# A change to a kernel

A Trainium2 kernel in raw Bass. Each change is traced through the code before it is run; then its result is given, and at the end why.

## The inputs

From the reference program:

~~~python
D_MODEL = 1024
BATCH = 1
SEQ = 1024
DEPTH = 1
N_META = 16
GRID_W = 64
BRANCH_W = D_MODEL // 2
D_MIX = 3 * BRANCH_W
NORM_EPS = 1e-6
NA_HD = 64
NA_HEADS = BRANCH_W // NA_HD
WIN_R = 8
WIN_C = 16
GLA_HEADS = 4
GLA_DV = BRANCH_W // GLA_HEADS
GLA_DK = GLA_DV // 2
GLA_KW = GLA_HEADS * GLA_DK
GLA_LR = 16
GLA_NORMALIZER = 16.0
GLA_CHUNK = 64
GLA_NORM_EPS = 1e-5
RW_N = 64
RW_HEADS = BRANCH_W // RW_N
RW_W_LORA = 64
RW_A_LORA = 64
RW_V_LORA = 32
RW_GN_EPS = 64e-5
CONV_W = 3
NA_COLS = 4 * BRANCH_W
GLA_COLS = 2 * GLA_KW + 2 * BRANCH_W + 2 * GLA_LR
RW_SHIFT_COLS = 3 * BRANCH_W + 2 * RW_W_LORA + 2 * RW_A_LORA
RW_COLS = RW_SHIFT_COLS + BRANCH_W
P_IN = NA_COLS + GLA_COLS + RW_COLS
_first_inputs = first_inputs
_narrow_inputs = first_inputs
DEPTH_2 = 2
N_MIXERS = 2
HEAD_DIM = 64
N_Q_HEADS = D_MODEL // HEAD_DIM
N_KV_HEADS = N_Q_HEADS // 4
GQA_GROUP = N_Q_HEADS // N_KV_HEADS
WINDOW = 128
BLOCK = 128
ROT_DIM = HEAD_DIM // 4
ROPE_THETA = 500000.0
def setup_inputs(seed=0):
    out = dict(first_inputs(seed))
    for name, value in second_inputs(seed + 1).items():
        if name != "x":
            out[name + "_2"] = value
    return out
def setup_inputs(seed=0):
    import zlib
    import numpy as np
    out = dict(_drawn_inputs(seed))
    spreads = {}
    factors = {'attn_sink_2': 64.0, 'lru_b_rgate_2': 55.421, 'lru_b_igate_2': 33.595}
    for name, (base, spread) in spreads.items():
        noise = np.random.default_rng([zlib.crc32(name.encode()), seed]).standard_normal(out[name].shape)
        drawn = base * np.exp(spread * noise) if base else spread * noise
        out[name] = __import__('jax').numpy.asarray(drawn.astype(out[name].dtype))
    for name, factor in factors.items():
        out[name] = (out[name] * factor).astype(out[name].dtype)
    return out
~~~

## The kernel

This version passes the check below. Parts that the changes do not touch are left out, as marked.

~~~python
from contextlib import ExitStack, contextmanager
import numpy as np
import concourse.bass as bass
from concourse import mybir
F32 = mybir.dt.float32
I32 = mybir.dt.int32
ALU = mybir.AluOpType
ACT = mybir.ActivationFunctionType
AX = mybir.AxisListType
P = 128
class Count:
    def __init__(self, core, name):
        self.sem = core.ctx.enter_context(core.nc.semaphore(name))
        self.n, self.core = 0, core
        core.counts.append(self)
    def mark(self):
        return self, self.n, self.core.epoch
class Line(Count):
    def __init__(self, core, name, eng, chained):
        super().__init__(core, name)
        self.eng, self.chained, self.seen = eng, chained, {}
    def after(self, *marks):
        for m in marks:
            if m is None:
                continue
            c, n, epoch = m.mark() if isinstance(m, Count) else m
            if epoch == self.core.epoch and n > self.seen.get(c, 0):
                self.eng.wait_ge(c.sem, n)
                self.seen[c] = n
    def start(self, marks):
        self.after(*marks)
        if self.chained:
            self.after(self)
    def done(self, ins):
        ins.then_inc(self.sem, 1)
        self.n += 1
        return self.mark()
class Elementwise(Line):
    def tt(self, out, a, b, op, after=()):
        self.start(after)
        return self.done(self.eng.tensor_tensor(out, a, b, op))
    def ts(self, out, a, s1, op0, s2=None, op1=None, after=()):
        self.start(after)
        if op1 is None:
            return self.done(self.eng.tensor_scalar(out, a, s1, None, op0))
        return self.done(self.eng.tensor_scalar(out, a, s1, s2, op0, op1))
    def stt(self, out, a, s, b, op0, op1, after=()):
        self.start(after)
        return self.done(self.eng.scalar_tensor_tensor(out, a, s, b, op0, op1))
    def copy(self, out, a, after=()):
        self.start(after)
        return self.done(self.eng.tensor_copy(out, a))
    def fill(self, out, value, after=()):
        self.start(after)
        return self.done(self.eng.memset(out, value))
    def recip(self, out, a, after=()):
        self.start(after)
        return self.done(self.eng.reciprocal(out, a))
    def reduce(self, out, a, op, after=()):
        self.start(after)
        return self.done(self.eng.tensor_reduce(out, a, AX.X, op))
    def scan(self, out, keep, add, after=()):
        self.start(after)
        return self.done(self.eng.tensor_tensor_scan(out, keep, add, 0.0, ALU.mult, ALU.add))
class Activations(Line):
    def act(self, out, a, func, bias=0.0, scale=1.0, accum=None, after=()):
        self.start(after)
        return self.done(self.eng.activation(out, a, func, bias=bias, scale=scale, accum_out=accum))
    def copy(self, out, a, after=()):
        return self.act(out, a, ACT.Copy, after=after)
class Products(Line):
    def mm(self, out, lhsT, rhs, start=True, stop=True, after=()):
        self.start(after)
        return self.done(self.eng.matmul(out, lhsT, rhs, start=start, stop=stop))
    def turn(self, out, a, ident, after=()):
        self.start(after)
        return self.done(self.eng.transpose(out, a, ident))
class Core:
    def __init__(self, nc, ctx):
        self.nc, self.ctx, self.counts, self.epoch = nc, ctx, [], 0
        self.V = Elementwise(self, "vector_done", nc.vector, True)
        self.G = Elementwise(self, "gpsimd_done", nc.gpsimd, True)
        self.A = Activations(self, "scalar_done", nc.scalar, True)
        self.T = Products(self, "tensor_done", nc.tensor, False)
        self.S = Line(self, "sync_done", nc.sync, False)
        self.lines = [self.V, self.G, self.A, self.T, self.S]
        self.loads, self.phases = {}, 0
    def dma(self, name, out, in_, after=(), line=None):
        line = line or self.S
        if name not in self.loads:
            self.loads[name] = Count(self, name)
        c = self.loads[name]
        line.after(*after)
        line.eng.dma_start(out, in_).then_inc(c.sem, 16)
        c.n += 16
        return c.mark()
    def barrier(self):
        self.S.after(*self.loads.values())
        self.nc.all_engine_barrier()
        used = [c for c in self.counts if c.n]
        for c in used:
            self.nc.sync.sem_clear(c.sem)
        self.nc.all_engine_barrier()
        self.epoch += 1
        for c in self.counts:
            c.n = 0
        for line in self.lines:
            line.seen = {}
    @contextmanager
    def loop(self, n):
        self.barrier()
        with self.nc.Fori(0, n) as i:
            yield i
            self.barrier()
def one(ap, i, dim=0):
    return ap[i] if dim == 0 else ap[:, i]
D = 1024
KD = D // P
SEQ = 1024
META = 16
CH = 64
X0 = CH
M0 = X0 - META
COLS = X0 + SEQ
NC = SEQ // CH
SPANS = [(M0, META), (X0, 512), (X0 + 512, 512)]
BW = 512
NA_COLS, GLA_COLS = 4 * BW, 3 * BW + 32
RW0 = NA_COLS + GLA_COLS
HALF = (slice(0, 64), slice(64, 128))
WIN_R, WIN_C = 8, 16
RPB_R, RPB_C = 2 * WIN_R - 1, 2 * WIN_C - 1
RPB_PAD = CH
NEG = -1e30
RB = 4
def sigmoid_of(k, out, x, bias=0.0, after=()):
    e = k.A.act(out, x, ACT.Exp, bias=bias, scale=-1.0, after=after)
    k.V.ts(out, out, 1.0, ALU.add, after=[e])
    return k.V.recip(out, out)
def constants(k, sb):
    G = k.G
    c = {}
    def mask(name, cols, conds):
        m = c[name] = sb(name, [P, cols], F32)
        G.fill(m[:, :], 1.0)
        for base, col, part in conds:
            G.start(())
            G.done(G.eng.affine_select(out=m[:, :], in_=m[:, :], compare_op=ALU.is_ge, fill=0.0, base=base,
                                       pattern=[[col, cols]], channel_multiplier=part))
# ... lines 150 to 162 left out
    m = c["halves"] = sb("halves", [P, P], F32)
# ... lines 164 to 166 left out
    return c
def rms_scale(k, st, x, rows, eps, dump, after=()):
    a = k.A.act(dump, x, ACT.Square, accum=st[0:rows, 0:1], after=after)
    k.V.ts(st[0:rows, 0:1], st[0:rows, 0:1], 1.0 / D, ALU.mult, eps, ALU.add, after=[a])
    a = k.A.act(st[0:rows, 0:1], st[0:rows, 0:1], ACT.Sqrt, after=[k.V])
    return k.V.recip(st[0:rows, 1:2], st[0:rows, 0:1], after=[a])
def block_one_norm(k, c, ps, io, hnT, sb):
    xt = sb("x_tile", [P, D], F32)
    dump = sb("squares", [P, D], F32)
    st = sb("norm_stats", [P, 2], F32)
    gcol = sb("norm_g_cols", [P, KD], F32)
    m = k.dma("norm_g_in", gcol[:, :], io["norm_g_cols"])
    k.G.fill(hnT[:, :, 0:M0], 0.0)
    def tile(src, rows, col):
        load = k.dma("x_in", xt[0:rows, :], src)
        r = rms_scale(k, st, xt[0:rows, :], rows, 1e-6, dump[0:rows, :], after=[load])
        k.V.ts(xt[0:rows, :], xt[0:rows, :], st[0:rows, 1:2], ALU.mult)
        k.T.after(k.V, k.G)
        for b in range(KD):
            t = k.T.turn(ps[b // 4][:, (b % 4) * P:(b % 4) * P + rows], xt[0:rows, b * P:(b + 1) * P],
                         c["ident"][0:rows, 0:rows])
        for half in range(2):
            src_ps = ps[half][:, 0:512].rearrange("p (b t) -> p b t", b=4)[:, :, 0:rows]
            g = gcol[:, 4 * half:4 * half + 4].unsqueeze(2).broadcast_to([P, 4, rows])
            k.V.tt(hnT[:, 4 * half:4 * half + 4, col], src_ps, g, ALU.mult, after=[t, m])
# ... lines 192 to 194 left out
class Projector:
    def __init__(self, k, ps, w_in, hnT, sb, ring):
        self.k, self.ps, self.hnT, self.ring, self.n = k, ps, hnT, ring, 0
        self.w = w_in[0].rearrange("(k p) c -> p k c", p=P)
        self.bufs = [sb(f"w_block{i}", [P, KD, P], F32) for i in range(ring)]
        self.used = [None] * ring
        self.evac = [None, None]
        self.side = 1
        self.loads = []
    def reset(self):
        self.used, self.evac, self.n, self.loads = [None] * self.ring, [None, None], 0, []
    def load(self, cols, width=P):
        b = self.n % self.ring
        self.n += 1
        mark = self.k.dma(f"w_in{b}", self.bufs[b][:, :, 0:width], self.w[:, :, cols], after=[self.used[b]])
        self.loads.append((b, mark, width))
    def part(self, half, cols):
        b = self.n % self.ring
        self.mark = self.k.dma(f"w_in{b}", self.bufs[b][:, :, half], self.w[:, :, cols], after=[self.used[b]])
    def whole(self):
        self.loads.append((self.n % self.ring, self.mark, P))
        self.n += 1
    def block(self, take, spans=SPANS):
        k = self.k
        b, mark, width = self.loads.pop(0)
# ... lines 220 to 228 left out
        got = []
# ... lines 230 to 232 left out
def silu_block(k, pr, out, tmp, off=X0):
    def take(j, col, n, z, m):
        s = slice(col - off, col - off + n)
        sigmoid_of(k, tmp[:, s], z, after=[m, k.V])
        return [k.V.tt(out[:, s], z, tmp[:, s], ALU.mult)]
    pr.block(take, SPANS[1:])
def copy_block(k, pr, out):
    def take(j, col, n, z, m):
        return [k.A.copy(out[0:z.shape[0], col:col + n], z, after=[m])]
    pr.block(take)
def attention_branch(k, c, ps, io, hnT, mix, sb):
    V, A, T, G = k.V, k.A, k.T, k.G
    NP = BW // P
# ... lines 246 to 252 left out
    bias = sb("na_bias", [P, BW // P * RPB_R, CH], F32)
# ... lines 254 to 259 left out
    st = sb("na_stats", [P, 4], F32)
# ... lines 261 to 263 left out
        for base, col, q in ((WIN_C // 2, 1, -1), (WIN_C // 2 - 1, -1, 1)):
# ... lines 265 to 269 left out
        for e, (base, q) in enumerate(((WIN_C // 2 - 1, -1), (-(CH - WIN_C // 2), 1))):
# ... lines 271 to 287 left out
    with k.loop(NP) as p:
# ... lines 289 to 304 left out
        A.copy(vm[:, :], ps[6][0:META, 0:P], after=[t])
        def grid_row(r, first, dr0):
            qs = bass.ds(r * CH + X0, CH)
            for h in HALF:
# ... lines 309 to 340 left out
def keep_masks(k, sb):
    keep = sb("keep", [P, 2, COLS], F32)
    k.G.fill(keep[:, :, :], 1.0)
    for d, at in ((0, 0), (1, CH - 1)):
        m = k.G.fill(keep[:, d, :].rearrange("p (c t) -> p c t", t=CH)[:, :, at:at + 1], 0.0)
    return keep, m
def chunk_sums(k, out, x, keep, d, after=()):
    V = k.V
    if d == 0:
        return V.scan(out[:, :], keep[:, 0, :], x[:, :], after=after)
    V.scan(out[:, 0:X0], keep[:, 0, 0:X0], x[:, 0:X0], after=after)
    back = slice(COLS - 1, X0 - 1, -1)
    return V.scan(out[:, back], keep[:, 1, back], x[:, back])
def chunk_ends(k, out, e, d):
    v = e[:, :].rearrange("p (c t) -> p c t", t=CH)
    if d == 0:
        return k.V.copy(out[:, :], v[:, :, CH - 1])
    k.V.copy(out[:, 0:1], v[:, 0:1, CH - 1])
    return k.V.copy(out[:, 1:], v[:, 1:, 0])
def both(*steps):
    steps = list(steps)
    while steps:
        for s in list(steps):
            if next(s, StopIteration) is StopIteration:
                steps.remove(s)
def spread(line, pair, src, n, after=()):
    for h in HALF:
        m = line.copy(pair[h, 0:n, h], src[h, :].rearrange("p (c t) -> p c t", t=CH), after=after)
    return m
def gla_branch(k, c, ps, io, hnT, mix, sb):
    V, A, T, G = k.V, k.A, k.T, k.G
    pr = Projector(k, ps, io["w_in"], hnT, sb, 4)
    keep, _ = keep_masks(k, sb)
# ... lines 374 to 401 left out
    base = NA_COLS
# ... lines 403 to 406 left out
    def chunks(d, n, first, seq, order):
        w, S = small[d], state[d]
        K = ps[4 * d:4 * d + 4]
# ... lines 410 to 455 left out
            def take(j, col, n, z, m, h=h):
                dst = vT[:, :, :, :].rearrange("p c h t -> p h c t")[:, h]
                if n < CH:
                    return [A.copy(dst[:, 0, M0:X0], z, after=[m])]
                return [A.copy(dst[:, col // CH:(col + n) // CH, :], z.rearrange("p (c t) -> p c t", t=CH), after=[m])]
# ... lines 461 to 501 left out
DECAY = float(np.exp(-0.5))
def rwkv_branch(k, c, ps, io, hnT, mix, sb):
    V, A, T, G = k.V, k.A, k.T, k.G
    pr = Projector(k, ps, io["w_in"], hnT, sb, 3)
    keep, _ = keep_masks(k, sb)
# ... lines 507 to 510 left out
    kt, bt, at, rt = ([full(f"{n}{d}") for d in range(2)] for n in ("kt", "bt", "at", "rt"))
# ... lines 512 to 546 left out
    def conv_block(out, blk):
        def take(j, col, n, z, m):
            return [A.copy(raw[:, 1 + col:1 + col + n], z, after=[m, V])]
        pr.block(take)
        s = slice(M0, COLS)
        tap = lambda i: conv[:, i, blk]
        V.ts(out[:, s], raw[:, 1 + M0:1 + COLS], tap(1), ALU.mult, after=[A, G])
        V.stt(out[:, s], raw[:, M0:COLS], tap(0), out[:, s], ALU.mult, ALU.add)
        V.stt(out[:, s], raw[:, 2 + M0:2 + COLS], tap(2), out[:, s], ALU.mult, ALU.add)
# ... lines 556 to 561 left out
    def chunks(d, n, first, seq, order):
        w, S = small[d], state[d]
        K = ps[4 * d:4 * d + 4]
# ... lines 565 to 582 left out
        less, more, upto = ("before", "after", "upto64") if forwards else ("after", "before", "from64")
# ... lines 584 to 593 left out
        for b, (src, dst) in enumerate((("a2", "aT"), ("b2", "bT"), ("k2", "kT"), ("v2", "vT"))):
            for j in range(n):
                t = T.turn(K[b][:, j * P:j * P + P], w[src][:, j, :], c["ident"][:, :])
        for b, dst in enumerate(("aT", "bT", "kT", "vT")):
# ... lines 598 to 660 left out
    with k.loop(4) as p:
# ... lines 662 to 672 left out
        def group_sum(x, s, after):
            return T.mm(ps[7][:, 0:s.stop - s.start], c["halves"][:, :], x[:, s], after=after)
# ... lines 675 to 683 left out
        for d in range(2):
            def lora(x, which, bias, out):
                for col, n in SPANS:
                    s = slice(col, col + n)
                    t = T.mm(ps[6][:, 0:n], up2[HALF[d], which, :], x[HALF[d], s], after=[A])
                    sigmoid_of(k, out[:, s], ps[6][:, 0:n], bias=bias[:, d, bass.ds(p, 1)], after=[t, V])
# ... lines 690 to 737 left out
NT = SEQ // P
ALPHA = 4 ** 0.25
LN_EPS = 1e-5
def row_in(k, name, t, src):
    return k.dma(name, t[:, :], src.partition_broadcast(P))
def layer_norm_tile(k, st, y, total, g, b, out, dump):
    V, A, G = k.V, k.A, k.G
    V.ts(st[:, 0:1], total, -1.0 / D, ALU.mult)
    a = A.act(dump, y, ACT.Square, bias=st[:, 0:1], accum=st[:, 1:2], after=[V])
    V.ts(st[:, 1:2], st[:, 1:2], 1.0 / D, ALU.mult, LN_EPS, ALU.add, after=[a])
    a = A.act(st[:, 1:2], st[:, 1:2], ACT.Sqrt, after=[V])
    V.recip(st[:, 2:3], st[:, 1:2], after=[a])
    V.ts(y, y, st[:, 0:1], ALU.add, st[:, 2:3], ALU.mult)
    v = V.tt(y, y, g, ALU.mult)
    return G.tt(out, y, b, ALU.add, after=[v])
def out_project(k, ps, sb, src, blocks, w, finish):
    A, T = k.A, k.T
# ... lines 755 to 759 left out
    with k.loop(NT // 2) as i:
        marks = [k.dma(f"out_in{u}", xt[u][:, :, :],
                       src[0:blocks, :, bass.ds((2 * i + u) * P, P)].rearrange("b p t -> p b t")) for u in range(2)]
        for u in range(2):
# ... lines 764 to 768 left out
            finish(2 * i + u, ps[2 * u:2 * u + 2], t)
def tile_of(X, t):
    return one(X, t, 1)
def block_one_out(k, ps, io, mix, X, sb):
    V, A = k.V, k.A
    y = sb("h_tile", [P, D], F32)
    xin = sb("h_in", [P, D], F32)
    dump = sb("squares", [P, D], F32)
    g = sb("final_g", [P, D], F32)
    st = sb("out_stats", [P, 2], F32)
    row_in(k, "final_g_in", g, io["final_norm_g"])
    def finish(t, banks, m):
        x = k.dma("h_in", xin[:, :], io["x"][0, bass.ds(t * P, P), :], after=[V])
        for h in range(2):
            s = slice(512 * h, 512 * h + 512)
            V.tt(y[:, s], banks[h][:, :], xin[:, s], ALU.add, after=[m, x, A])
        rms_scale(k, st, y[:, :], P, 1e-6, dump[:, :], after=[V])
        V.stt(tile_of(X, t), y[:, :], st[:, 1:2], g[:, :], ALU.mult, ALU.mult)
    out_project(k, ps, sb, mix, 12, io["w_out"][0], finish)
def mixer_out(k, ps, io, mix, blocks, w, layer, X, sb):
    V, A, G = k.V, k.A, k.G
    y = sb("y_tile", [P, D], F32)
    dump = sb("squares", [P, D], F32)
    g, b = sb("ln_g", [P, D], F32), sb("ln_b", [P, D], F32)
    st = sb("ln_stats", [P, 6], F32)
    row_in(k, "ln_in", g, io["ln_mix_g_2"][layer])
    row_in(k, "ln_in", b, io["ln_mix_b_2"][layer])
    def finish(t, banks, m):
        for h in range(2):
            s = slice(512 * h, 512 * h + 512)
            V.start([m, A, G])
            V.done(V.eng.scalar_tensor_tensor(y[:, s], tile_of(X, t)[:, s], ALPHA, banks[h][:, :], ALU.mult, ALU.add,
                                              accum_out=st[:, 3 + h:4 + h]))
        V.tt(st[:, 5:6], st[:, 3:4], st[:, 4:5], ALU.add)
        layer_norm_tile(k, st, y[:, :], st[:, 5:6], g[:, :], b[:, :], tile_of(X, t), dump[:, :])
    out_project(k, ps, sb, mix, blocks, w, finish)
def turned(k, c, ps, X, tile, take):
    with k.loop(NT) as t:
        m = k.A.copy(tile[:, :], tile_of(X, t))
        k.T.after(m)
        for b in range(KD):
            m = k.T.turn(ps[b // 4][:, (b % 4) * P:(b % 4) * P + P], tile[:, b * P:(b + 1) * P], c["ident"][:, :])
        take(t, m)
def transpose_x(k, c, ps, X, xT, sb):
    tile = sb("x_tile", [P, D], F32)
    def take(t, m):
        for h in range(2):
            (k.V if h else k.A).copy(xT[:, 4 * h:4 * h + 4, bass.ds(t * P, P)],
                                     ps[h][:, :].rearrange("p (b t) -> p b t", b=4), after=[m])
    turned(k, c, ps, X, tile, take)
def windowed_attention(k, c, ps, io, X, mix, sb):
    V, A, T, G = k.V, k.A, k.T, k.G
    HQ, HK, HD = 16, 4, 64
    BAND = 3 * P
# ... lines 823 to 841 left out
    st = sb("a_st", [P, 5, 4], F32)
# ... lines 843 to 847 left out
        for base, col, part in rules:
# ... lines 849 to 868 left out
    def rotary(out):
        def take(j, col, n, z, m):
            s = slice(col, col + n)
            a = A.copy(raw[:, s], z, after=[m, V, T])
            t = T.mm(ps[6 + j][:, 0:n], rot[:, :], raw[:, s], after=[a, V])
            V.tt(tmp[:, s], ps[6 + j][:, 0:n], sin[:, s], ALU.mult, after=[t])
            g = G.tt(out[:, s], raw[:, s], cos[:, s], ALU.mult, after=[a, V])
            return [V.tt(out[:, s], out[:, s], tmp[:, s], ALU.add, after=[g])]
        pr.block(take, spans)
    def block(qb, g, e):
        scale = HD ** -0.5
        m1 = A.copy(qw[:, :, :], qT[:, :, bass.ds(qb * P, P)])
# ... lines 881 to 920 left out
        for line in (A, G, T):
# ... lines 922 to 927 left out
def lru(k, c, ps, io, X, mix, sb):
    V, A, T, G = k.V, k.A, k.T, k.G
    BLK = 256
# ... lines 931 to 953 left out
    L = lam[:, :, :]
    V.stt(e, L, -1.0, L, ALU.mult, ALU.min)
    a = A.act(e, e, ACT.Exp, after=[V])
    V.ts(s, e, 2.0, ALU.add, after=[a])
# ... lines 958 to 968 left out
    with k.loop(4) as n:
# ... lines 970 to 977 left out
        for x in range(2):
            def take(j, col, m_, z, m):
                return [A.copy(raw[:, 2 + col:2 + col + m_], z, after=[m, V, G])]
            pr.block(take, spans)
# ... lines 982 to 985 left out
        for x in range(2):
            def take(j, col, m_, z, m):
                s = slice(col, col + m_)
                a = A.act(t1[:, s], z, ACT.Square, after=[m, V])
                V.ts(t1[:, s], t1[:, s], 0.044715, ALU.mult, 1.0, ALU.add, after=[a])
                V.tt(t1[:, s], t1[:, s], z, ALU.mult)
                a = A.act(t1[:, s], t1[:, s], ACT.Exp, scale=-2 * (2 / np.pi) ** 0.5, after=[V])
                V.ts(t1[:, s], t1[:, s], 1.0, ALU.add, after=[a])
                V.recip(t1[:, s], t1[:, s])
                return [V.tt(gate[:, x, s], z, t1[:, s], ALU.mult)]
            pr.block(take, spans)
        for x in range(2):
            for z in range(2):
# ... lines 999 to 1016 left out
                V.tt(t1[:, :], t1[:, :], xc[:, x, :], ALU.mult)
                o, back = (hf, slice(0, SEQ)) if z == 0 else (hb, slice(SEQ - 1, None, -1))
                V.scan(o[:, back], a_[:, back], t1[:, back])
            V.tt(hf[:, :], hf[:, :], hb[:, :], ALU.add)
            V.tt(gate[:, x, :], gate[:, x, :], hf[:, :], ALU.mult)
        k.dma("mix_out", mix[bass.ds(2 * n, 2), :, :].rearrange("x p t -> p x t"), gate[:, :, :], after=[V])
NE, FF, CAP = 16, 1024, 128
def moe(k, c, ps, io, layer, X, out, sb):
    nc, V, A, T, G = k.nc, k.V, k.A, k.T, k.G
    CHUNKS = 12
    ring = sb("ring", [P, CHUNKS, 2 * FF], F32)
    Y = sb("Y", [P, NT, D], F32)
    tile = sb("m_tile", [P, D], F32)
    xs = sb("m_xs", [P, D], F32)
    Pm, Pg, PgT = (sb(f"m_{n}", [P, NT, CAP], F32) for n in ("pick", "pick_gated", "place"))
    hid, ys = sb("m_hid", [P, FF], F32), sb("m_ys", [P, D], F32)
    wr = sb("m_router", [P, KD, NE], F32)
    aff = sb("m_aff", [P, NT, NE], F32)
    slot = sb("m_slot", [P, NT, NE], F32)
    st = sb("m_st", [P, 6], F32)
    iota = sb("m_iota", [P, CAP], F32)
    landed = [k.ctx.enter_context(nc.semaphore(f"slab_landed{layer}_{i}")) for i in range(CHUNKS)]
    gu, dn = io["moe_w_gate_up_2"][layer], io["moe_w_down_2"][layer]
    def load(e, i, after=()):
        k.S.after(*after)
        if i < 8:
            src, dst = one(gu, e)[i * P:(i + 1) * P, :], ring[:, i, :]
        else:
            src = one(dn, e)[(i - 8) * 2 * P:(i - 7) * 2 * P, :].rearrange("(a p) d -> p a d", p=P)
            dst = ring[:, i, :].rearrange("p (a d) -> p a d", a=2)
        nc.sync.dma_start(dst, src).then_inc(landed[i], 16)
    def arrived(i):
        nc.tensor.wait_ge(landed[i], 16)
        nc.tensor.sem_clear(landed[i])
    m = k.dma("router_in", wr[:, :, :], io["moe_w_router_2"][layer].rearrange("(k p) e -> p k e", p=P))
    for i in range(CHUNKS):
        load(0, i)
    G.start(())
    G.done(G.eng.iota(iota[:, :], pattern=[[1, CAP]], base=0, channel_multiplier=0,
                      allow_small_or_imprecise_dtypes=True))
    affT, work, sel = (b[0:NE, :] for b in (xs, hid, ys))
    top = Pm[0:NE, 0, 0:8]
    def route(t, m):
        for h in range(2):
            V.copy(Pg[:, 4 * h:4 * h + 4, :], ps[h][:, :].rearrange("p (b t) -> p b t", b=4), after=[m])
        T.after(V)
        for d in range(KD):
            m = T.mm(ps[2][:, 0:NE], Pg[:, d, :], wr[:, d, :], start=d == 0, stop=d == KD - 1)
        V.reduce(st[:, 0:1], ps[2][:, 0:NE], ALU.max, after=[m])
        V.ts(st[:, 1:2], st[:, 0:1], -1.0, ALU.mult)
        a = A.act(PgT[:, 0, 0:NE], ps[2][:, 0:NE], ACT.Exp, bias=st[:, 1:2], accum=st[:, 2:3], after=[V])
        V.recip(st[:, 3:4], st[:, 2:3], after=[a])
        V.ts(PgT[:, 1, 0:NE], PgT[:, 0, 0:NE], st[:, 3:4], ALU.mult)
        a = A.copy(tile_of(aff, t), PgT[:, 1, 0:NE], after=[V])
        m = T.turn(ps[3][0:NE, 0:P], PgT[:, 1, 0:NE], c["ident"][:, :], after=[V])
        V.copy(affT[:, bass.ds(t * P, P)], ps[3][0:NE, 0:P], after=[m])
        V.ts(tile_of(Y, t), tile[:, :], ALPHA, ALU.mult)
    turned(k, c, ps, X, tile, route)
    V.copy(work, affT)
    for i in range(CAP // 8):
        V.start(())
        V.done(V.eng.max(top, work))
        V.start(())
        V.done(V.eng.match_replace(work, top, work, -1.0))
    V.ts(sel, work, 0.0, ALU.is_lt)
    V.fill(affT, 1.0)
    V.scan(work, affT, sel)
    V.tt(work, work, sel, ALU.mult)
    v = V.ts(work, work, -1.0, ALU.add)
    T.after(v)
    for t in range(NT):
        m = T.turn(ps[4][:, t * NE:(t + 1) * NE], work[:, t * P:(t + 1) * P], c["ident"][0:NE, 0:NE])
    V.copy(slot[:, :, :], ps[4][:, 0:NT * NE].rearrange("p (t e) -> p t e", e=NE), after=[m])
    def expert(e, last):
        at = lambda x: x[:, :, bass.ds(e, 1)].broadcast_to([P, NT, CAP])
        v = V.tt(Pm[:, :, :], iota[:, :].unsqueeze(1).broadcast_to([P, NT, CAP]), at(slot), ALU.is_equal)
        g = G.tt(Pg[:, :, :], Pm[:, :, :], at(aff), ALU.mult, after=[v])
        T.after(v)
        for d in range(KD):
            for t in range(NT):
                m = T.mm(ps[4 + d // 4][:, (d % 4) * P:(d % 4) * P + P], X[:, t, d * P:(d + 1) * P], Pm[:, t, :],
                         start=t == 0, stop=t == NT - 1)
            if d % 4 == 3:
                h = d // 4
                a = (V if h else A).copy(xs[:, 512 * h:512 * h + 512], ps[4 + h][:, :], after=[m])
                T.after(a)
        T.after(g)
        for t in range(NT):
            m = T.turn(ps[6 + t // 4][:, (t % 4) * P:(t % 4) * P + P], Pg[:, t, :], c["ident"][:, :])
        for h in range(2):
            pm = A.copy(PgT[:, 4 * h:4 * h + 4, :], ps[6 + h][:, :].rearrange("p (b t) -> p b t", b=4), after=[m])
        for d in range(KD):
            arrived(d)
            for j in range(4):
                m = T.mm(ps[j][:, :], xs[:, d * P:(d + 1) * P], ring[:, d, 512 * j:512 * j + 512], start=d == 0,
                         stop=d == KD - 1)
            if not last:
                load(e + 1, d, after=[m])
        for h in range(2):
            s = slice(512 * h, 512 * h + 512)
            a = A.act(hid[:, s], ps[h][:, :], ACT.Exp, scale=-1.0, after=[m])
            V.ts(hid[:, s], hid[:, s], 1.0, ALU.add, after=[a])
            V.recip(hid[:, s], hid[:, s])
            V.tt(hid[:, s], hid[:, s], ps[h][:, :], ALU.mult)
            v = V.tt(hid[:, s], hid[:, s], ps[2 + h][:, :], ALU.mult)
            T.after(v)
            for b in range(4 * h, 4 * h + 4):
                t_ = T.turn(ps[4 + h][:, (b % 4) * P:(b % 4) * P + P], hid[:, b * P:(b + 1) * P], c["ident"][:, :])
            a = A.copy(xs[:, s], ps[4 + h][:, :], after=[t_])
        T.after(a, pm)
        for d in range(KD):
            if d % 2 == 0:
                arrived(8 + d // 2)
            for j in range(2):
                m = T.mm(ps[6 + j][:, :], xs[:, d * P:(d + 1) * P],
                         ring[:, 8 + d // 2, (d % 2) * D + 512 * j:(d % 2) * D + 512 * j + 512], start=d == 0,
                         stop=d == KD - 1)
            if d % 2 and not last:
                load(e + 1, 8 + d // 2, after=[m])
        for h in range(2):
            a = A.copy(ys[:, 512 * h:512 * h + 512], ps[6 + h][:, :], after=[m])
        T.after(a)
        read = [None, None]
        for t in range(NT):
            T.after(read[t % 2])
            for h in range(2):
                m = T.mm(ps[2 * (t % 2) + h][:, :], PgT[:, t, :], ys[:, 512 * h:512 * h + 512])
            for h in range(2):
                s = slice(512 * h, 512 * h + 512)
                read[t % 2] = V.tt(Y[:, t, s], Y[:, t, s], ps[2 * (t % 2) + h][:, :], ALU.add, after=[m])
    with k.loop(NE - 1) as e:
        expert(e, False)
    expert(NE - 1, True)
    k.barrier()
    g, b = Pm[:, :, :].rearrange("p a b -> p (a b)"), Pg[:, :, :].rearrange("p a b -> p (a b)")
    k.dma("ffn_ln_in", g, io["ln_ffn_g_2"][layer].partition_broadcast(P))
    k.dma("ffn_ln_in", b, io["ln_ffn_b_2"][layer].partition_broadcast(P))
    with k.loop(NT) as t:
        a = A.act(tile[:, :], tile_of(Y, t), ACT.Copy, accum=st[:, 3:4])
        V.after(a)
        layer_norm_tile(k, st, tile[:, :], st[:, 3:4], g, b, tile_of(X, t), hid[:, :])
        if out is not None:
            k.dma("final_out", out[0, bass.ds(t * P, P), :], tile_of(X, t), after=[G])
_INS = ["x", "meta", "norm_g", "w_in", "w_out", "gla_g_up", "gla_g_b", "gla_norm_g", "rw_conv", "rw_w0", "rw_w_up",
        "rw_a0", "rw_a_up", "rw_k_k", "rw_k_a", "rw_r_k", "rw_ln_g", "rw_ln_b", "final_norm_g", "attn_w_qkv_2",
        "attn_w_o_2", "attn_sink_2", "lru_w_in_2", "lru_conv_w_2", "lru_conv_b_2", "lru_w_rgate_2", "lru_b_rgate_2",
        "lru_w_igate_2", "lru_b_igate_2", "lru_lambda_2", "lru_w_out_2", "moe_w_router_2", "moe_w_gate_up_2",
        "moe_w_down_2", "ln_mix_g_2", "ln_mix_b_2", "ln_ffn_g_2", "ln_ffn_b_2"]
_COLS = ["norm_g", "gla_g_b", "gla_norm_g", "rw_conv", "rw_w0", "rw_a0", "rw_k_k", "rw_k_a", "rw_r_k", "rw_ln_g",
         "rw_ln_b", "lru_conv_w_2", "lru_conv_b_2", "lru_b_rgate_2", "lru_b_igate_2", "lru_lambda_2"]
def phase(nc, k):
    @contextmanager
    def held():
        with ExitStack() as ctx:
            k.phases += 1
            yield lambda name, shape, dt, n=k.phases: ctx.enter_context(nc.sbuf_tensor(f"{name}_{n}", shape, dt))
            k.barrier()
    return held()
def program(nc, io, out, mix):
    with ExitStack() as ctx:
        k = Core(nc, ctx)
        ps = [ctx.enter_context(nc.psum_tensor(f"bank{i}", [P, 512], F32)) for i in range(8)]
        c = constants(k, lambda name, shape, dt: ctx.enter_context(nc.sbuf_tensor(name, shape, dt)))
        with phase(nc, k) as own:
            hnT = own("hnT", [P, KD, COLS], F32)
            for stage in (
                lambda sb: block_one_norm(k, c, ps, io, hnT, sb),
                lambda sb: attention_branch(k, c, ps, io, hnT, mix, sb),
                lambda sb: gla_branch(k, c, ps, io, hnT, mix, sb),
                lambda sb: rwkv_branch(k, c, ps, io, hnT, mix, sb),
            ):
                with phase(nc, k) as sb:
                    stage(sb)
        with phase(nc, k) as own:
            X = own("X", [P, NT, D], F32)
            for stage in (
                lambda sb: block_one_out(k, ps, io, mix, X, sb),
                lambda sb: windowed_attention(k, c, ps, io, X, mix, sb),
                lambda sb: mixer_out(k, ps, io, mix, 8, io["attn_w_o_2"][0], 0, X, sb),
                lambda sb: moe(k, c, ps, io, 0, X, None, sb),
                lambda sb: lru(k, c, ps, io, X, mix, sb),
                lambda sb: mixer_out(k, ps, io, mix, 8, io["lru_w_out_2"][0], 1, X, sb),
                lambda sb: moe(k, c, ps, io, 1, X, out, sb),
            ):
                with phase(nc, k) as sb:
                    stage(sb)
def rope_tables():
    rot = 16
    angle = np.arange(SEQ, dtype=np.float32) * (
        np.float32(500000.0) ** (-np.arange(0, rot, 2, dtype=np.float32) / rot))[:, None]
    cos, sin, turn = np.ones((P, SEQ), np.float32), np.zeros((P, SEQ), np.float32), np.zeros((P, P), np.float32)
    for h in (0, 64):
        for i in range(rot // 2):
            for at in (h + i, h + i + rot // 2):
                cos[at], sin[at] = np.cos(angle[i]), np.sin(angle[i])
            turn[h + i + rot // 2, h + i] = -1.0
            turn[h + i, h + i + rot // 2] = 1.0
    return {"rope_cos": cos, "rope_sin": sin, "rope_turn": turn}
def layouts(inputs):
    arrays = {name: np.ascontiguousarray(inputs[name]) for name in _INS}
    arrays.update(rope_tables())
    for name in _COLS:
        a = np.asarray(inputs[name])
        a = a.reshape(-1, a.shape[-1] // P, P)
        arrays[name + "_cols"] = np.ascontiguousarray(a.transpose(2, 0, 1).reshape(P, -1))
    arrays["rpb_padded"] = np.pad(np.ascontiguousarray(inputs["na_rpb"]).reshape(-1), RPB_PAD)
    return arrays
def kernel(**inputs):
    import concourse.bacc as _bacc
    from concourse.bass_utils import run_bass_kernel_spmd as _run
    nc = _bacc.Bacc("TRN2", target_bir_lowering=False, num_devices=1)
    arrays = layouts(inputs)
    io = {name: nc.dram_tensor(f"in_{name}", a.shape, mybir.dt.from_np(a.dtype), kind="ExternalInput").ap()
          for name, a in arrays.items()}
    out = nc.dram_tensor("out", (1, SEQ, D), F32, kind="ExternalOutput").ap()
    mix = nc.dram_tensor("mix", (12, P, SEQ), F32, kind="Internal").ap()
    program(nc, io, out, mix)
    return _run(nc, [{f"in_{name}": a for name, a in arrays.items()}], core_ids=[0]).results[0]["out"]
~~~

## The check

Each version is built for the chip and then run in the instruction-level simulator with its race detector on. The run must end, and the outputs must be finite and agree with the reference within bounds. A version can fail by a data race, a semaphore race, a deadlock, NaN or inf, wrong values, a read of memory that it has not written, or a refusal by the build. The simulator fills memory that was never written with NaN and refuses most reads of bytes that still belong to an earlier tile.

## Change 1, to the kernel above

~~~diff
--- before.py
+++ after.py
@@ -4,6 +4,7 @@
 from concourse import mybir
 F32 = mybir.dt.float32
 I32 = mybir.dt.int32
+U32 = mybir.dt.uint32
 ALU = mybir.AluOpType
 ACT = mybir.ActivationFunctionType
 AX = mybir.AxisListType
@@ -85,6 +86,7 @@
         self.S = Line(self, "sync_done", nc.sync, False)
         self.lines = [self.V, self.G, self.A, self.T, self.S]
         self.loads, self.phases = {}, 0
+        self.landed = [ctx.enter_context(nc.semaphore(f"slab_landed{i}")) for i in range(SLABS)]
     def dma(self, name, out, in_, after=(), line=None):
         line = line or self.S
         if name not in self.loads:
@@ -1021,142 +1023,173 @@
             V.tt(gate[:, x, :], gate[:, x, :], hf[:, :], ALU.mult)
         k.dma("mix_out", mix[bass.ds(2 * n, 2), :, :].rearrange("x p t -> p x t"), gate[:, :, :], after=[V])
 NE, FF, CAP = 16, 1024, 128
-def moe(k, c, ps, io, layer, X, out, sb):
+HALF_FF = FF // 2
+SLABS = 24
+AHEAD = 3
+def slab(io, layer, e, i):
+    if i < 16:
+        h, d = i // 8, i % 8
+        w = one(io["moe_w_gate_up_2"][layer], e)[d * P:(d + 1) * P, :]
+        return w.rearrange("p (x c) -> p x c", x=2)[:, :, h * HALF_FF:(h + 1) * HALF_FF]
+    w = one(io["moe_w_down_2"][layer], e)[(i - 16) * P:(i - 15) * P, :]
+    return w.rearrange("p (x c) -> p x c", x=2)
+def moe(k, c, ps, io, layer, X, rows, out, sb):
     nc, V, A, T, G = k.nc, k.V, k.A, k.T, k.G
-    CHUNKS = 12
-    ring = sb("ring", [P, CHUNKS, 2 * FF], F32)
-    Y = sb("Y", [P, NT, D], F32)
-    tile = sb("m_tile", [P, D], F32)
-    xs = sb("m_xs", [P, D], F32)
-    Pm, Pg, PgT = (sb(f"m_{n}", [P, NT, CAP], F32) for n in ("pick", "pick_gated", "place"))
-    hid, ys = sb("m_hid", [P, FF], F32), sb("m_ys", [P, D], F32)
+    x_rows, y_rows = rows
+    ring = sb("ring", [P, SLABS, 2, HALF_FF], F32)
+    tile = [sb(f"m_tile{i}", [P, D], F32) for i in range(2)]
+    turned_x = [sb(f"m_turned{i}", [P, KD, P], F32) for i in range(2)]
+    scaled = [sb(f"m_scaled{i}", [P, D], F32) for i in range(2)]
+    xg = sb("m_picked", [P, D], F32)
+    xs, hs = sb("m_picked_T", [P, D], F32), sb("m_hidden_T", [P, FF], F32)
+    hid, ys = sb("m_hidden", [P, FF], F32), sb("m_ys", [P, D], F32)
     wr = sb("m_router", [P, KD, NE], F32)
-    aff = sb("m_aff", [P, NT, NE], F32)
-    slot = sb("m_slot", [P, NT, NE], F32)
-    st = sb("m_st", [P, 6], F32)
-    iota = sb("m_iota", [P, CAP], F32)
-    landed = [k.ctx.enter_context(nc.semaphore(f"slab_landed{layer}_{i}")) for i in range(CHUNKS)]
-    gu, dn = io["moe_w_gate_up_2"][layer], io["moe_w_down_2"][layer]
+    affT = sb("m_aff", [NE, SEQ], F32)
+    top, at = sb("m_top", [NE, CAP], F32), sb("m_top_at", [NE, CAP], U32)
+    atf = sb("m_top_at_float", [NE, CAP], F32)
+    gates, tokens = sb("m_gates", [P, NE], F32), sb("m_tokens", [P, NE], I32)
+    pick = [sb(f"m_pick{i}", [P, 1], I32) for i in range(AHEAD)]
+    st = [sb(f"m_st{i}", [P, 6], F32) for i in range(2)]
+    aff = [sb(f"m_aff_tile{i}", [P, NE], F32) for i in range(2)]
+    landed = k.landed
     def load(e, i, after=()):
         k.S.after(*after)
-        if i < 8:
-            src, dst = one(gu, e)[i * P:(i + 1) * P, :], ring[:, i, :]
-        else:
-            src = one(dn, e)[(i - 8) * 2 * P:(i - 7) * 2 * P, :].rearrange("(a p) d -> p a d", p=P)
-            dst = ring[:, i, :].rearrange("p (a d) -> p a d", a=2)
-        nc.sync.dma_start(dst, src).then_inc(landed[i], 16)
+        nc.sync.dma_start(ring[:, i, :, :], slab(io, layer, e, i)).then_inc(landed[i], 16)
     def arrived(i):
         nc.tensor.wait_ge(landed[i], 16)
         nc.tensor.sem_clear(landed[i])
     m = k.dma("router_in", wr[:, :, :], io["moe_w_router_2"][layer].rearrange("(k p) e -> p k e", p=P))
-    for i in range(CHUNKS):
+    for i in range(SLABS):
         load(0, i)
-    G.start(())
-    G.done(G.eng.iota(iota[:, :], pattern=[[1, CAP]], base=0, channel_multiplier=0,
-                      allow_small_or_imprecise_dtypes=True))
-    affT, work, sel = (b[0:NE, :] for b in (xs, hid, ys))
-    top = Pm[0:NE, 0, 0:8]
-    def route(t, m):
+    def route(t, u):
+        K = ps[4 * u:4 * u + 4]
+        m = A.copy(tile[u][:, :], tile_of(X, t))
+        g = G.ts(scaled[u][:, :], tile[u][:, :], ALPHA, ALU.mult, after=[m])
+        k.dma(f"x_rows_out{u}", x_rows[bass.ds(t * P, P), :], tile[u][:, :], after=[m], line=A)
+        k.dma(f"y_rows_out{u}", y_rows[bass.ds(t * P, P), :], scaled[u][:, :], after=[g], line=A)
+        yield
+        T.after(m)
+        for b in range(KD):
+            m = T.turn(K[b // 4][:, (b % 4) * P:(b % 4) * P + P], tile[u][:, b * P:(b + 1) * P], c["ident"][:, :])
         for h in range(2):
-            V.copy(Pg[:, 4 * h:4 * h + 4, :], ps[h][:, :].rearrange("p (b t) -> p b t", b=4), after=[m])
-        T.after(V)
+            m1 = (V if h else A).copy(turned_x[u][:, 4 * h:4 * h + 4, :], K[h][:, :].rearrange("p (b t) -> p b t", b=4),
+                                      after=[m])
+            T.after(m1)
+        yield
         for d in range(KD):
-            m = T.mm(ps[2][:, 0:NE], Pg[:, d, :], wr[:, d, :], start=d == 0, stop=d == KD - 1)
-        V.reduce(st[:, 0:1], ps[2][:, 0:NE], ALU.max, after=[m])
-        V.ts(st[:, 1:2], st[:, 0:1], -1.0, ALU.mult)
-        a = A.act(PgT[:, 0, 0:NE], ps[2][:, 0:NE], ACT.Exp, bias=st[:, 1:2], accum=st[:, 2:3], after=[V])
-        V.recip(st[:, 3:4], st[:, 2:3], after=[a])
-        V.ts(PgT[:, 1, 0:NE], PgT[:, 0, 0:NE], st[:, 3:4], ALU.mult)
-        a = A.copy(tile_of(aff, t), PgT[:, 1, 0:NE], after=[V])
-        m = T.turn(ps[3][0:NE, 0:P], PgT[:, 1, 0:NE], c["ident"][:, :], after=[V])
-        V.copy(affT[:, bass.ds(t * P, P)], ps[3][0:NE, 0:P], after=[m])
-        V.ts(tile_of(Y, t), tile[:, :], ALPHA, ALU.mult)
-    turned(k, c, ps, X, tile, route)
-    V.copy(work, affT)
-    for i in range(CAP // 8):
-        V.start(())
-        V.done(V.eng.max(top, work))
-        V.start(())
-        V.done(V.eng.match_replace(work, top, work, -1.0))
-    V.ts(sel, work, 0.0, ALU.is_lt)
-    V.fill(affT, 1.0)
-    V.scan(work, affT, sel)
-    V.tt(work, work, sel, ALU.mult)
-    v = V.ts(work, work, -1.0, ALU.add)
+            m = T.mm(K[2][:, 0:NE], turned_x[u][:, d, :], wr[:, d, :], start=d == 0, stop=d == KD - 1)
+        V.reduce(st[u][:, 0:1], K[2][:, 0:NE], ALU.max, after=[m])
+        v = V.ts(st[u][:, 1:2], st[u][:, 0:1], -1.0, ALU.mult)
+        a = A.act(aff[u][:, :], K[2][:, 0:NE], ACT.Exp, bias=st[u][:, 1:2], accum=st[u][:, 2:3], after=[v])
+        yield
+        V.recip(st[u][:, 3:4], st[u][:, 2:3], after=[a])
+        v = V.ts(aff[u][:, :], aff[u][:, :], st[u][:, 3:4], ALU.mult)
+        m = T.turn(K[3][0:NE, 0:P], aff[u][:, :], c["ident"][:, :], after=[v])
+        V.copy(affT[:, bass.ds(t * P, P)], K[3][0:NE, 0:P], after=[m])
+        yield
+    with k.loop(NT // 2) as t:
+        both(route(2 * t, 0), route(2 * t + 1, 1))
+    for i in range(0, CAP, 8):
+        s = slice(i, i + 8)
+        for ins in (lambda: V.eng.max(top[:, s], affT[:, :]),
+                    lambda: V.eng.max_index(at[:, s], top[:, s], affT[:, :]),
+                    lambda: V.eng.match_replace(affT[:, :], top[:, s], affT[:, :], -1.0)):
+            V.start(())
+            V.done(ins())
+    v = V.copy(atf[:, :], at[:, :])
     T.after(v)
-    for t in range(NT):
-        m = T.turn(ps[4][:, t * NE:(t + 1) * NE], work[:, t * P:(t + 1) * P], c["ident"][0:NE, 0:NE])
-    V.copy(slot[:, :, :], ps[4][:, 0:NT * NE].rearrange("p (t e) -> p t e", e=NE), after=[m])
-    def expert(e, last):
-        at = lambda x: x[:, :, bass.ds(e, 1)].broadcast_to([P, NT, CAP])
-        v = V.tt(Pm[:, :, :], iota[:, :].unsqueeze(1).broadcast_to([P, NT, CAP]), at(slot), ALU.is_equal)
-        g = G.tt(Pg[:, :, :], Pm[:, :, :], at(aff), ALU.mult, after=[v])
-        T.after(v)
-        for d in range(KD):
-            for t in range(NT):
-                m = T.mm(ps[4 + d // 4][:, (d % 4) * P:(d % 4) * P + P], X[:, t, d * P:(d + 1) * P], Pm[:, t, :],
-                         start=t == 0, stop=t == NT - 1)
-            if d % 4 == 3:
-                h = d // 4
-                a = (V if h else A).copy(xs[:, 512 * h:512 * h + 512], ps[4 + h][:, :], after=[m])
-                T.after(a)
-        T.after(g)
-        for t in range(NT):
-            m = T.turn(ps[6 + t // 4][:, (t % 4) * P:(t % 4) * P + P], Pg[:, t, :], c["ident"][:, :])
-        for h in range(2):
-            pm = A.copy(PgT[:, 4 * h:4 * h + 4, :], ps[6 + h][:, :].rearrange("p (b t) -> p b t", b=4), after=[m])
-        for d in range(KD):
-            arrived(d)
-            for j in range(4):
-                m = T.mm(ps[j][:, :], xs[:, d * P:(d + 1) * P], ring[:, d, 512 * j:512 * j + 512], start=d == 0,
-                         stop=d == KD - 1)
-            if not last:
-                load(e + 1, d, after=[m])
-        for h in range(2):
-            s = slice(512 * h, 512 * h + 512)
-            a = A.act(hid[:, s], ps[h][:, :], ACT.Exp, scale=-1.0, after=[m])
-            V.ts(hid[:, s], hid[:, s], 1.0, ALU.add, after=[a])
-            V.recip(hid[:, s], hid[:, s])
-            V.tt(hid[:, s], hid[:, s], ps[h][:, :], ALU.mult)
-            v = V.tt(hid[:, s], hid[:, s], ps[2 + h][:, :], ALU.mult)
-            T.after(v)
-            for b in range(4 * h, 4 * h + 4):
-                t_ = T.turn(ps[4 + h][:, (b % 4) * P:(b % 4) * P + P], hid[:, b * P:(b + 1) * P], c["ident"][:, :])
-            a = A.copy(xs[:, s], ps[4 + h][:, :], after=[t_])
-        T.after(a, pm)
-        for d in range(KD):
-            if d % 2 == 0:
-                arrived(8 + d // 2)
-            for j in range(2):
-                m = T.mm(ps[6 + j][:, :], xs[:, d * P:(d + 1) * P],
-                         ring[:, 8 + d // 2, (d % 2) * D + 512 * j:(d % 2) * D + 512 * j + 512], start=d == 0,
-                         stop=d == KD - 1)
-            if d % 2 and not last:
-                load(e + 1, 8 + d // 2, after=[m])
-        for h in range(2):
-            a = A.copy(ys[:, 512 * h:512 * h + 512], ps[6 + h][:, :], after=[m])
-        T.after(a)
-        read = [None, None]
-        for t in range(NT):
-            T.after(read[t % 2])
+    T.turn(ps[4][:, 0:NE], atf[:, :], c["ident"][0:NE, 0:NE])
+    m = T.turn(ps[4][:, NE:2 * NE], top[:, :], c["ident"][0:NE, 0:NE])
+    V.copy(tokens[:, :], ps[4][:, 0:NE], after=[m])
+    v = V.copy(gates[:, :], ps[4][:, NE:2 * NE])
+    def gather(e, u, after=()):
+        G.copy(pick[u][:, :], tokens[:, bass.ds(e, 1)], after=after)
+        G.start(after)
+        if "gathered" not in k.loads:
+            k.loads["gathered"] = Count(k, "gathered")
+        n = k.loads["gathered"]
+        G.eng.indirect_dma_start(xg[:, :], None, x_rows[:, :],
+                                 bass.IndirectOffsetOnAxis(ap=pick[u][:, 0:1], axis=0)).then_inc(n.sem, 16)
+        n.n += 16
+        return n.mark()
+    def scatter(e, u, after=()):
+        if "scattered" not in k.loads:
+            k.loads["scattered"] = Count(k, "scattered")
+        n = k.loads["scattered"]
+        G.start([*after, n])
+        G.eng.indirect_dma_start(y_rows[:, :], bass.IndirectOffsetOnAxis(ap=pick[u][:, 0:1], axis=0), ys[:, :], None,
+                                 compute_op=ALU.add).then_inc(n.sem, 16)
+        n.n += 16
+        return n.mark()
+    def turn_tokens(got):
+        for b in range(KD):
+            m = T.turn(ps[4 + b // 4][:, (b % 4) * P:(b % 4) * P + P], xg[:, b * P:(b + 1) * P], c["ident"][:, :],
+                       after=[got])
+        return [(V if h else A).copy(xs[:, 512 * h:512 * h + 512], ps[4 + h][:, :], after=[m]) for h in range(2)]
+    def experts(first, n, more):
+        got, ready = None, None
+        scattered = None
+        for x in range(n):
+            e = first + x
+            if ready is None:
+                ready = turn_tokens(None)
+            T.after(*ready)
+            nxt = more or x < n - 1
+            got = gather(e + 1, (x + 1) % AHEAD, after=[T, scattered]) if nxt else None
+            halves = []
             for h in range(2):
-                m = T.mm(ps[2 * (t % 2) + h][:, :], PgT[:, t, :], ys[:, 512 * h:512 * h + 512])
+                for d in range(KD):
+                    arrived(8 * h + d)
+                    for j in range(2):
+                        m = T.mm(ps[2 * h + j][:, :], xs[:, d * P:(d + 1) * P], ring[:, 8 * h + d, j, :], start=d == 0,
+                                 stop=d == KD - 1)
+                    if nxt:
+                        load(e + 1, 8 * h + d, after=[m])
+                s = slice(HALF_FF * h, HALF_FF * h + HALF_FF)
+                a = A.act(hid[:, s], ps[2 * h][:, :], ACT.Sigmoid, after=[m])
+                V.tt(hid[:, s], hid[:, s], ps[2 * h][:, :], ALU.mult, after=[a])
+                halves.append(V.tt(hid[:, s], hid[:, s], ps[2 * h + 1][:, :], ALU.mult))
             for h in range(2):
-                s = slice(512 * h, 512 * h + 512)
-                read[t % 2] = V.tt(Y[:, t, s], Y[:, t, s], ps[2 * (t % 2) + h][:, :], ALU.add, after=[m])
-    with k.loop(NE - 1) as e:
-        expert(e, False)
-    expert(NE - 1, True)
+                T.after(halves[h])
+                for b in range(4 * h, 4 * h + 4):
+                    m = T.turn(ps[4 + b // 2 % 2][:, (2 * h + b % 2) * P:(2 * h + b % 2) * P + P],
+                               hid[:, b * P:(b + 1) * P], c["ident"][:, :])
+                got_h = [line.copy(hs[:, 512 * h + 256 * i:512 * h + 256 * i + 256],
+                                   ps[4 + i][:, 256 * h:256 * h + 256], after=[m]) for i, line in enumerate((A, V))]
+                T.after(*got_h)
+                for d in range(4 * h, 4 * h + 4):
+                    arrived(16 + d)
+                    for j in range(2):
+                        m = T.mm(ps[6 + j][:, :], hs[:, d * P:(d + 1) * P], ring[:, 16 + d, j, :], start=d == 0,
+                                 stop=d == KD - 1)
+                    if nxt:
+                        load(e + 1, 16 + d, after=[m])
+            if x < n - 1:
+                ready = turn_tokens(got)
+            A.act(ys[:, 0:512], ps[6][:, :], ACT.Copy, scale=gates[:, bass.ds(e, 1)], after=[m, scattered])
+            V.ts(ys[:, 512:], ps[7][:, :], gates[:, bass.ds(e, 1)], ALU.mult, after=[m, scattered])
+            scattered = scatter(e, x, after=[A, V])
+            T.after(A, V)
+    gather(0, 0, after=[v])
+    turns = (NE - 1) // AHEAD
+    with k.loop(turns) as i:
+        experts(i * AHEAD, AHEAD, True)
+    experts(NE - 1, 1, False)
     k.barrier()
-    g, b = Pm[:, :, :].rearrange("p a b -> p (a b)"), Pg[:, :, :].rearrange("p a b -> p (a b)")
-    k.dma("ffn_ln_in", g, io["ln_ffn_g_2"][layer].partition_broadcast(P))
-    k.dma("ffn_ln_in", b, io["ln_ffn_b_2"][layer].partition_broadcast(P))
-    with k.loop(NT) as t:
-        a = A.act(tile[:, :], tile_of(Y, t), ACT.Copy, accum=st[:, 3:4])
+    g, b = xs, hs
+    k.dma("ffn_ln_in", g[:, :], io["ln_ffn_g_2"][layer].partition_broadcast(P))
+    k.dma("ffn_ln_in", b[:, :], io["ln_ffn_b_2"][layer].partition_broadcast(P))
+    def norm(t, u):
+        m = k.dma(f"y_rows_in{u}", tile[u][:, :], y_rows[bass.ds(t * P, P), :])
+        a = A.act(scaled[u][:, :], tile[u][:, :], ACT.Copy, accum=st[u][:, 3:4], after=[m])
+        yield
         V.after(a)
-        layer_norm_tile(k, st, tile[:, :], st[:, 3:4], g, b, tile_of(X, t), hid[:, :])
+        layer_norm_tile(k, st[u], tile[u][:, :], st[u][:, 3:4], g[:, :], b[:, :], tile_of(X, t), scaled[u][:, :])
         if out is not None:
-            k.dma("final_out", out[0, bass.ds(t * P, P), :], tile_of(X, t), after=[G])
+            k.dma(f"final_out{u}", out[0, bass.ds(t * P, P), :], tile_of(X, t), after=[G])
+        yield
+    with k.loop(NT // 2) as t:
+        both(norm(2 * t, 0), norm(2 * t + 1, 1))
 _INS = ["x", "meta", "norm_g", "w_in", "w_out", "gla_g_up", "gla_g_b", "gla_norm_g", "rw_conv", "rw_w0", "rw_w_up",
         "rw_a0", "rw_a_up", "rw_k_k", "rw_k_a", "rw_r_k", "rw_ln_g", "rw_ln_b", "final_norm_g", "attn_w_qkv_2",
         "attn_w_o_2", "attn_sink_2", "lru_w_in_2", "lru_conv_w_2", "lru_conv_b_2", "lru_w_rgate_2", "lru_b_rgate_2",
@@ -1172,7 +1205,7 @@
             yield lambda name, shape, dt, n=k.phases: ctx.enter_context(nc.sbuf_tensor(f"{name}_{n}", shape, dt))
             k.barrier()
     return held()
-def program(nc, io, out, mix):
+def program(nc, io, out, mix, rows):
     with ExitStack() as ctx:
         k = Core(nc, ctx)
         ps = [ctx.enter_context(nc.psum_tensor(f"bank{i}", [P, 512], F32)) for i in range(8)]
@@ -1193,10 +1226,10 @@
                 lambda sb: block_one_out(k, ps, io, mix, X, sb),
                 lambda sb: windowed_attention(k, c, ps, io, X, mix, sb),
                 lambda sb: mixer_out(k, ps, io, mix, 8, io["attn_w_o_2"][0], 0, X, sb),
-                lambda sb: moe(k, c, ps, io, 0, X, None, sb),
+                lambda sb: moe(k, c, ps, io, 0, X, rows, None, sb),
                 lambda sb: lru(k, c, ps, io, X, mix, sb),
                 lambda sb: mixer_out(k, ps, io, mix, 8, io["lru_w_out_2"][0], 1, X, sb),
-                lambda sb: moe(k, c, ps, io, 1, X, out, sb),
+                lambda sb: moe(k, c, ps, io, 1, X, rows, out, sb),
             ):
                 with phase(nc, k) as sb:
                     stage(sb)
@@ -1230,5 +1263,6 @@
           for name, a in arrays.items()}
     out = nc.dram_tensor("out", (1, SEQ, D), F32, kind="ExternalOutput").ap()
     mix = nc.dram_tensor("mix", (12, P, SEQ), F32, kind="Internal").ap()
-    program(nc, io, out, mix)
+    rows = [nc.dram_tensor(name, (SEQ, D), F32, kind="Internal").ap() for name in ("x_rows", "y_rows")]
+    program(nc, io, out, mix, rows)
     return _run(nc, [{f"in_{name}": a for name, a in arrays.items()}], core_ids=[0]).results[0]["out"]
~~~

### Trace

**Step 1. Inventory, in diff order.**
- `U32` is added. `Core` gets `self.landed`, 24 semaphores `slab_landed0..23`, which replace 12 per layer.
- `slab()` maps 24 slabs: 0-15 are halves of gate/up, 16-23 are rows of down.
- `moe` tiles: `ring [P,24,2,512]`; pairs `tile`, `turned_x`, `scaled`, `st`, `aff`; `xg`, `xs`, `hs`, `hid`, `ys`; `affT`, `top`, `at`, `atf`; `gates`, `tokens`; `pick` x3.
- `route` becomes a generator over banks `ps[4u..4u+3]` and writes DRAM `x_rows`, `y_rows` from the A queue.
- Top-k uses `max`, `max_index`, `match_replace`; two turns go into `ps[4]`.
- `gather`/`scatter` use indirect DMAs with counts `gathered`, `scattered`; `turn_tokens` uses `ps[4]`, `ps[5]`.
- `experts` replaces `expert`, with a loop of 5 trips of 3, plus one tail expert.
- `norm` reads `y_rows`. `program` and `kernel` pass `rows`.

**Step 2. Names and semaphores.** `SLABS` is defined below `Core` but read only when `Core(nc, ctx)` runs, so it resolves. Slab semaphores stay at 24 in all. Does sharing them over two layers leave a stale value? Each expert calls `arrived` for 0-15 and 16-23 once, and expert 15 issues no further load, so all are 0 at the end of a layer. Layer 1's `load(0, i)` comes after phase barriers that follow those clears.

**Step 3. Space.** Ring: 24*2*512*4 = 96 KiB, as before. `Y` (32 KiB) goes. X 32, three pairs 24, five singles 20, `affT` 4, small tiles about 2.5: about 178.5 KiB, against over 188 before. The total shrinks.

**Step 4. `route`, trip 0.** u=0 uses banks 0-3 and u=1 banks 4-7.
- `m = A.copy(tile[u]...)`, then G scales with `after=[m]`. The two DMAs wait on `m` and `g`. G touches only SBUF.
- T waits on `m`, turns into K[0], K[1]. A copies K[0], V copies K[1], and `T.after(m1)` sits inside the loop, so both are awaited.
- K[2]: V reduces, then A reads with `after=[v]`, and v follows the reduce in V's chain. No shared access of that bank.
- K[3] gets `[16,128]` from `aff [128,16]`; V copies it to `affT`. Columns t*128 run over t = 0..7.

Trip 1 rewrites `tile` and `scaled`. Are the DMAs finished? `barrier` does `self.S.after(*self.loads.values())`, which includes `x_rows_out0` and the rest. Closed there.

**Step 5. Top-k.** Sixteen rounds of 8 fill columns 0..127 of `top` and `at`. Every instruction goes through `V.start(())`, which waits on V itself, so `max_index` reads finished `top` and runs before `match_replace` alters `affT`. `at` is U32, `atf` F32, with integers below 1024. The turns write `ps[4]` columns 0:16 and 16:32 as `[128,16]`; V copies with `after=[m]`, the later turn. A second start clears only written bits in that bank, as the Trainium skill's PSUM page states, and neither accumulates. `tokens` becomes exact int32. Equal affinities within one expert would make the index search matter; the Trainium skill does not say what repeated values return. Exact ties among float softmax values are unlikely.

**Step 6. Gather, first trip.** `gather(0, 0, after=[v])`: v is the `gates` copy, chained after `tokens`. `G.copy(pick[0])`, then `G.start` waits for it before the indirect DMA. x_rows is complete through the route loop's barriers. In the loop `ready is None`, so `turn_tokens(None)` reads `xg` without its own wait. Is the gather landed? `k.loop` begins with a barrier, and "gathered" is in `k.loads` at 16. Yes.

x=0: T turns `xg`, copies give `ready`, `T.after(*ready)`. Then `gather(1, 1, after=[T, None])` waits for all turns, so `xg` is free. x=1: `gather(2,2, after=[T, scattered])`. x=2: `gather(e+1, 0)` rewrites `pick[0]`, last used by scatter 0. `scattered` is scatter 1's mark, 32, and before scatter 1 G had waited for 16 in `gather(2,2, after=[T, scattered])`. Closed. Next trip's scatter x=0 uses `pick[0]`: right token list. The tail expert 15 gets `pick[0]` from trip 4, x=2, e+1 = 15.

**Step 7. Shared DMA semaphores.** The DMA page warns about two in-flight DMAs on one semaphore. Gather x+1 starts only after T's turns, which waited for `got`; within a trip G waits for the count of one scatter before it issues the next. Neither count has two open DMAs. The loop-end barrier awaits 48 of each before clearing.

**Step 8. Expert banks.** Gate/up use `ps[0..3]`. Half 0 is read by A then V while T writes 2 and 3. The next expert's write to `ps[0]` follows `T.after(A, V)`. Hidden turns: h=0 puts b=0,1 in `ps[4]` and 2,3 in `ps[5]`, columns 0:256; h=1 uses 256:512. The copies read `256*h` and write `512*h+256*i`, matching b order. `T.after(*got_h)` precedes the h=1 turns, so T does not enter a bank being read. Down accumulates in `ps[6]`, `ps[7]` over d = 0..7, with turns in other banks only.

`turn_tokens(got)` at the end writes `ps[4]`, `ps[5]` after both `got_h`. Its copies overwrite `xs` after `m`, a later T instruction than the gate products; the TensorE page says matmuls complete in order.

**Step 9. `ys` and scatter.** A and V write halves from different banks with `after=[m, scattered]`; `m` here is the outer down product, as `turn_tokens` has its own. Scatter waits on A and V. Its 128 rows are distinct given distinct indices, which the DMA page demands for accumulation. `y_rows` was seeded with ALPHA*x.

Scale as an operand `gates[:, bass.ds(e, 1)]` on ACT Copy: the ScalarE page allows `[128,1]` scale pointers. V's `ts` takes one too. `ACT.Sigmoid` is a listed function.

**Step 10. Slabs.** Slab i<16: gate half and up half, `[P,2,512]`, giving `ps[2h]` gate and `ps[2h+1]` up. Slabs 16+d are rows d*128 of down in two column halves, matching `ring[:, 16+d, j, :]`. Reload waits on `m`, j=1, which follows both the clear and both reads.

**Step 11. Deadlock?** G issues gather x+1 before scatter x; gather needs only earlier T work and scatter x-1. T's later turns need that gather. For the slab loads S depends on T only. No cycle.

**Step 12. `norm`.** `k.barrier()` awaits the last scatter. `xs` and `hs` are refilled as g and b, and the loop's barrier awaits them. `tile`, `scaled`, `st` are per u; `final_out` waits on G.

**Step 13. Weighing.** No fault survives. The riskiest access is the unwaited `xg` read in `turn_tokens(None)`, closed by `self.S.after(*self.loads.values())`. Remaining doubt lies in builder acceptance of the indirect calls and in ties. lru, constants and other partly omitted stages are untouched. The forecast is that the version passes.

Verdict before the run: it passes the check (chance of passing: 80 in 100).

### Result

The version failed with a semaphore race.

~~~text
SemaphoreRace: Pool (I-7224) drains, which waits for semaphore $152 gathered to reach 64, the software DGE's count for the DMAs it queued on it, but the semaphore is at 48 after being decremented or cleared without a dma_reset: on hardware Pool is still waiting (dma_reset the semaphore before clearing it).
~~~

## Trying a fix

The message belongs to Pool's drain on `gathered`: the software DGE's count is 64, the semaphore is at 48. `gather(0, 0, after=[v])` queues 16 before the loop. The barrier that opens `k.loop(turns)` clears the semaphore with `nc.sync.sem_clear(c.sem)`, which leaves the software count alone. Trip 0 queues three gathers, 48 more: 16 + 48 = 64 against 48. The change set this off with `G.eng.indirect_dma_start` on a count that `barrier` clears. `scattered` has the same slip: three scatters a trip would leave 48 against 96 in trip 1. The repair has to reset the software count wherever either semaphore is cleared, with its DMAs landed. `barrier` is the one place where both are cleared; leaving them uncleared would need waits that grow with the trip.

~~~diff
--- before.py
+++ after.py
@@ -14,4 +14,5 @@
         self.sem = core.ctx.enter_context(core.nc.semaphore(name))
         self.n, self.core = 0, core
+        self.soft = name in ("gathered", "scattered")
         core.counts.append(self)
     def mark(self):
@@ -102,5 +103,9 @@
         used = [c for c in self.counts if c.n]
         for c in used:
-            self.nc.sync.sem_clear(c.sem)
+            if c.soft:
+                self.nc.gpsimd.dma_reset(range(c.sem.num, c.sem.num + 1))
+                self.nc.gpsimd.sem_clear(c.sem)
+            else:
+                self.nc.sync.sem_clear(c.sem)
         self.nc.all_engine_barrier()
         self.epoch += 1
~~~

SP has awaited both counts before the first all-engine barrier, so no DMA is open when Pool resets and then clears them in its own order. The second barrier holds every engine until the clears are done, and trip 0 then counts 48 against 48. No space or semaphore is added. `dma_reset` takes a range of semaphore numbers, so the main risk is the handle's `num`. Value faults in the new `moe` may also have been hidden. Chance of passing: 68 in 100.

The patched version passed the check.

The pass bears out that resetting the Pool queue's count together with the clear closes the fault, and the range of one number was accepted. The patch cures the fault at both counts and gives up no part of the change; `scattered` was never tested alone, and the patched version was not run on a chip. One line of the forecast is too wide: "so no DMA is open". `load(e + 1, ...)` counts on `landed`, outside `k.loads`, so slab loads may be open there.

## Why change 1 failed

A semaphore that counts Pool-issued DMAs has a second count, kept by the software DGE, and a clear has to be paired with a `dma_reset` if Pool queues more DMAs on the semaphore before a later drain. The rule comes from the message; that DMAs issued from GpSimd take the software path is on the Trainium skill's DMA page. By the message a chip's Pool would still be waiting, hence a hang; not run on a chip. In the passing kernel the printed DMAs go out on the sync queue, so clearing their semaphores left no Pool count behind.

The trace in hindsight. Step 7 met the fault and passed it: "The loop-end barrier awaits 48 of each before clearing." It assumed that a completed DMA makes its semaphore free to clear, whichever queue issued it. Step 6 did the same at loop entry, taking the 16 in `k.loads` only as proof that the gather had landed.

The printed code shows the hazard's parts: `used = [c for c in self.counts if c.n]` includes the new counts, `sem_clear` follows, and the DMAs are issued through `G.eng`. That the software DGE keeps a total of its own is stated by the message alone.

Step 11's "No cycle" looked only at the engines' explicit waits and left out Pool's drain. Step 13's "No fault survives" and its forecast were false. It named the unwaited `xg` read as the riskiest access, and its argument that the barrier covers that read was sound. With both counts reset where they are cleared, the patched version passed, so no other fault in the new `moe` showed in the check.

To carry over. When a change moves DMAs onto the Pool queue, check that every clear of their semaphores is paired with a `dma_reset` once the DMAs have landed. Compare what has been queued since the last `dma_reset`, 16 for each DMA here, with the value that the semaphore can reach at Pool's next drain.
